# A change to a kernel

A Trainium2 kernel in raw Bass. Each change is traced through the code before it is run; then its result is given, and at the end why.

## The inputs

From the reference program:

~~~python
D_MODEL = 1024
BATCH = 1
SEQ = 512
DEPTH = 2
N_A = DEPTH // 2
N_B = DEPTH - N_A
POOL_WINDOWS = (2, 4, 8, 16)
N_GROUPS = len(POOL_WINDOWS)
GROUP_DIM = D_MODEL // N_GROUPS
N_HEADS = 8
HEAD_DIM = D_MODEL // (2 * N_HEADS)
V_DIM = 2 * HEAD_DIM
QK_WIDTH = N_HEADS * 2 * HEAD_DIM
V_WIDTH = N_HEADS * V_DIM
D_FF = 4 * D_MODEL
N_BUCKETS = 32
MAX_DISTANCE = 128
Q_BLOCK = 128
EPS = 1e-6
kernel_name = "yoco_pool_diffattn_hybrid"
_drawn_inputs = setup_inputs
def setup_inputs(seed: int = 0) -> dict:
    key = jax.random.key(seed)
    ks = jax.random.split(key, 24)
    f = jnp.float32
    nrm = lambda k, shape, sc: jax.random.normal(k, shape, f) * sc
    return {
        "x": nrm(ks[0], (BATCH, SEQ, D_MODEL), 1.0),
        "norm_mix": 1.0 + nrm(ks[1], (DEPTH, D_MODEL), 0.05),
        "norm_mlp": 1.0 + nrm(ks[2], (DEPTH, D_MODEL), 0.05),
        "pool_w": nrm(ks[3], (N_A, N_GROUPS, GROUP_DIM, GROUP_DIM), GROUP_DIM ** -0.5),
        "pool_scale": 1.0 + nrm(ks[4], (N_A, D_MODEL), 0.05),
        "kv_norm": 1.0 + nrm(ks[5], (D_MODEL,), 0.05),
        "w_kv": nrm(ks[6], (D_MODEL, QK_WIDTH + V_WIDTH), D_MODEL ** -0.5),
        "k_norm": 1.0 + nrm(ks[7], (HEAD_DIM,), 0.05),
        "rel_bias": nrm(ks[8], (N_BUCKETS, N_HEADS), 0.5),
        "w_q": nrm(ks[9], (N_B, D_MODEL, QK_WIDTH), D_MODEL ** -0.5),
        "q_norm": 1.0 + nrm(ks[10], (N_B, HEAD_DIM), 0.05),
        "lam_q1": nrm(ks[11], (N_B, HEAD_DIM), 0.1),
        "lam_k1": nrm(ks[12], (N_B, HEAD_DIM), 0.1),
        "lam_q2": nrm(ks[13], (N_B, HEAD_DIM), 0.1),
        "lam_k2": nrm(ks[14], (N_B, HEAD_DIM), 0.1),
        "subln": 1.0 + nrm(ks[15], (N_B, V_DIM), 0.05),
        "w_o": nrm(ks[16], (N_B, V_WIDTH, D_MODEL), V_WIDTH ** -0.5),
        "w_mlp_in": nrm(ks[17], (DEPTH, D_MODEL, D_FF), D_MODEL ** -0.5),
        "w_mlp_out": nrm(ks[18], (DEPTH, D_FF, D_MODEL), D_FF ** -0.5),
    }
def setup_inputs(seed=0):
    import zlib
    import numpy as np
    out = dict(_drawn_inputs(seed))
    spreads = {}
    factors = {'k_norm': 5.429,
     'q_norm': 5.02,
     'lam_k1': 3.189,
     'lam_q2': 3.628,
     'lam_k2': 5.322,
     'subln': 3.271}
    for name, (base, spread) in spreads.items():
        noise = np.random.default_rng([zlib.crc32(name.encode()), seed]).standard_normal(out[name].shape)
        drawn = base * np.exp(spread * noise) if base else spread * noise
        out[name] = __import__('jax').numpy.asarray(drawn.astype(out[name].dtype))
    for name, factor in factors.items():
        out[name] = (out[name] * factor).astype(out[name].dtype)
    return out
~~~

## The kernel

This version passes the check below. Parts that the changes do not touch are left out, as marked.

~~~python
import math
import numpy as np
import concourse.bass as bass
from concourse import mybir
from contextlib import ExitStack
D = 1024
S = 512
P = 128
KC = D // P
TT = S // P
WINDOWS = (2, 4, 8, 16)
G = len(WINDOWS)
GD = D // G
H = 8
HD = D // (2 * H)
FF = 4 * D
NB = 32
MAXD = 128
EPS = 1e-6
LAMBDA_INIT = 0.8 - 0.6 * math.exp(-0.3)
MASKED = -3.0e38
REL = 640
BAND = P + max(WINDOWS) - 1
UNIT = 2048
U_POOL = 0
U_MLP = (1, 53)
# ... lines 27 to 30 left out
HALF_CHUNKS = FF // P // 2
C_MIX, C_MLP, C_PSCALE, C_KV, C_QN, C_KN, C_SUB = 0, 16, 32, 40, 48, 49, 50
N_PARAM = 51
def distance_buckets():
    rel = np.arange(S - 1, -1, -1)
    exact = NB // 2
    nf = np.maximum(rel, 1).astype(np.float32)
# ... lines 38 to 46 stand in the diff
    with ctx:
        def sb(name, shape, dt=F32):
            return ctx.enter_context(nc.sbuf_tensor(name, shape, dt))
        def sem(name):
            return ctx.enter_context(nc.semaphore(name))
        xT = sb("xT", [P, KC, S])
        raw = [sb(f"raw{i}", [P, UNIT]) for i in range(2)]
        w_high_buf = [sb(f"w_high{i}", [P, UNIT], F32R) for i in range(2)]
        w_low_buf = [sb(f"w_low{i}", [P, UNIT], F32R) for i in range(2)]
        h_high_buf = sb("h_high_buf", [P, KC, S], F32R)
        h_low_buf = sb("h_low_buf", [P, KC, S], F32R)
        a_high_buf = sb("a_high_buf", [P, HALF_CHUNKS, S], F32R)
        a_low_buf = sb("a_low_buf", [P, HALF_CHUNKS, S], F32R)
        work = sb("work", [P, 11008])
        ident = sb("ident", [P, P])
        params = sb("params", [P, N_PARAM])
# ... lines 63 to 65 left out
        eps = sb("eps", [P, 1])
        qk_gain = sb("qk_gain", [P, 1])
        sub_gain = sb("sub_gain", [P, 1])
        rel_sb = sb("rel_sb", [NB, H])
        tok_ss = sb("tok_ss", [P, TT])
        tok_root = sb("tok_root", [P, TT])
# ... lines 72 to 74 left out
        lam_dots = sb("lam_dots", [P, 2])
        lam_exps = sb("lam_exps", [P, 2])
        neg_lam = sb("neg_lam", [P, 1])
        wait_cell = sb("wait_cell", [1, TT])
# ... lines 79 to 86 left out
        def region(at, n):
            return work[:, at:at + n]
# ... lines 89 to 93 left out
        p2_ring = [region(5376 + i * S, S) for i in range(2)]
        o_all = region(6400, H * S).rearrange("p (h t) -> p h t", h=H)
        rstd_bc = region(10496, S)
        relu_buf = [region(i * S, S) for i in range(2)]
        sq_buf = [region(1024 + i * S, S) for i in range(2)]
        ring = [region(2048 + i * S, S) for i in range(2)]
        ssum = region(3072, S)
        rexp = region(4096, S)
# ... lines 102 to 109 stand in the diff
        lam_sb = region(10624, 4 * HD).rearrange("p (v d) -> p v d", v=4)
        lam_junk = region(10880, HD)
# ... lines 112 to 117 stand in the diff
        AT_PLACE = [(0, 0), (1, 0), (2, 0), (1, 384)]
        AT_COLS = [512, 512, 256]
        bank = [ctx.enter_context(nc.psum_tensor(f"bank{i}", [P, S], F32)) for i in range(8)]
# ... lines 121 to 126 stand in the diff
        w_landed = [sem(f"w_landed{i}") for i in range(2)]
        bias_stored = sem("bias_stored")
        t_landed = sem("t_landed")
        out_stored = sem("out_stored")
        w_high = sem("w_high")
        w_low = sem("w_low")
        w_used = sem("w_used")
        consts_ready = sem("consts_ready")
        const_steps = sem("const_steps")
        params_turned = sem("params_turned")
        params_ready = sem("params_ready")
        bias_done = sem("bias_done")
        bias_rows_ready = sem("bias_rows_ready")
        tok_sq = sem("tok_sq")
        tok_rooted = sem("tok_rooted")
# ... lines 142 to 147 stand in the diff
        lam_exp = sem("lam_exp")
        lam_ready = sem("lam_ready")
        x_ready = sem("x_ready")
        h_high = sem("h_high")
        h_low = sem("h_low")
        norm_sq = sem("norm_sq")
        norm_sum = sem("norm_sum")
# ... lines 155 to 195 left out
        pv_done = sem("pv_done")
        o_copied = sem("o_copied")
        o_stat = sem("o_stat")
        o_rooted = sem("o_rooted")
        o_inverse = sem("o_inverse")
        o_spread = sem("o_spread")
        o_turned = sem("o_turned")
# ... lines 203 to 210 stand in the diff
        def landed(u0, i=0):
            count = 16 * (u0 // 2 + 1)
            if u0 % 2 and u0 >= U_WO:
                count += 16 * H + 16
            return count + 16 * i
        def head_landed(n):
            return 16 * (U_HEAD // 2) + 32 * (n + 1)
# ... lines 218 to 220 left out
        wo_v = w_o[0].rearrange("(k p) n -> p k n", p=P)
        win_v = [w_mlp_in[l].rearrange("(k p) n -> p k n", p=P) for l in range(2)]
        wout_v = [w_mlp_out[l].rearrange("(k p) n -> p k n", p=P) for l in range(2)]
        def tile3(t, k):
            return t[:, :].rearrange("p (k n) -> p k n", k=k)
        block = ctx.enter_context(nc.Block())
        @block.sync
# ... lines 228 to 234 stand in the diff
                slot_free(u)
                sp.dma_start(tile3(raw[s], KC), win_v[l][:, :, bass.ds(column, 2 * P)]).then_inc(w_landed[s], 16)
            def load_mlp(l):
# ... lines 238 to 244 stand in the diff
                        first = 0
                    with sp.Fori(first, 4) as i:
                        for j in range(2):
                            load_in(l, u0 + 2 * i + j, (u0 + j) % 2, half * 2048 + 512 * i + 256 * j)
                    for f in range(NF):
                        with sp.Fori(0, 2) as r:
                            for j in range(2):
                                u = u0 + 8 + 4 * f + j
                                slot_free(u + 2 * r)
                                sp.dma_start(tile3(raw[u % 2], 4),
                                             wout_v[l][:, bass.ds(half * HALF_CHUNKS + 8 * r + 4 * j, 4), f * S:(f + 1) * S])\
                                  .then_inc(w_landed[u % 2], 16)
            load_mlp(0)
            with sp.Fori(0, H) as n:
                slot_free(U_HEAD + 2 * n)
                sp.dma_start(tile3(raw[1][:, 0:1024], KC), wk_v[:, :, bass.ds(n * P, P)]).then_inc(w_landed[1], 16)
                sp.dma_start(tile3(raw[1][:, 1024:2048], KC), wq_v[:, :, bass.ds(n * P, P)]).then_inc(w_landed[1], 16)
                slot_free(U_HEAD + 1 + 2 * n)
                sp.dma_start(tile3(raw[0][:, 0:1024], KC), wk_v[:, :, bass.ds(D + n * P, P)]).then_inc(w_landed[0], 16)
            for f in range(NF):
                for q in range(2):
                    u = U_WO + 2 * f + q
                    slot_free(u)
                    if u == U_WO:
                        for b in range(2):
                            sp.dma_start(tile3(raw[1][:, b * 1024:(b + 1) * 1024], 2),
                                         wo_v[:, 2 * b:2 * b + 2, 0:S]).then_inc(w_landed[1], 16)
                    else:
                        sp.dma_start(tile3(raw[u % 2], 4), wo_v[:, 4 * q:4 * q + 4, f * S:(f + 1) * S])\
                          .then_inc(w_landed[u % 2], 16)
            load_mlp(1)
            for f in range(NF):
                for i in range(TT):
                    sp.wait_ge(y_copied[i % 2], 2 * f + i // 2 + 1)
                    sp.dma_start(out[0, i * P:(i + 1) * P, f * S:(f + 1) * S], out_sb[:, i, f * S:(f + 1) * S])\
                      .then_inc(out_stored, 16)
            sp.wait_ge(out_stored, 16 * NF * TT)
        @block.gpsimd
        def _(pool):
            steps = [0]
            def done(instruction):
                steps[0] += 1
                instruction.then_inc(const_steps, 1)
                pool.wait_ge(const_steps, steps[0])
            done(pool.memset(ident[:, :], 0.0))
            done(pool.affine_select(out=ident[:, :], in_=ident[:, :], compare_op=ALU.not_equal, fill=1.0, base=0,
                                    pattern=[[-1, P]], channel_multiplier=1))
            done(pool.memset(all_ones[:, :], 1.0))
            done(pool.memset(a_high_buf[:, 0, :].bitcast(F32), 0.0))
            done(pool.memset(all_halves[:, :], 0.5))
            done(pool.memset(group_ones[:, :], 0.0))
# ... lines 296 to 312 stand in the diff
            pool.wait_ge(w_used, U_HEAD)
            for q in (q_hi, q_lo):
                done(pool.memset(q[0][HD:P, :].bitcast(F32), 0.0))
                done(pool.memset(q[1][0:HD, :].bitcast(F32), 0.0))
            for h in range(H):
                if h:
                    pool.wait_ge(s_taken, 8 * h)
                pool.dma_start(bias_tile, bass.AP(tensor=scratch.tensor, offset=h * P * REL + P - 1, ap=[[REL - 1, P], [1, S]]))\
                    .then_inc(t_landed, 16)
        @block.scalar
        def _(act):
            def split_high(u, s, landed_count, cols=UNIT):
                act.wait_ge(w_landed[s], landed_count)
                if not isinstance(u, int) or u >= 2:
                    act.wait_ge(w_used, u - 1)
                act.activation(w_high_buf[s][:, 0:cols], raw[s][:, 0:cols], ACT.Copy).then_inc(w_high, 1)
            def input_high(dst, src, gain):
                act.activation(dst, src, ACT.Copy, scale=gain).then_inc(h_high, 1)
            def norm_squares(n):
                for c in range(KC):
                    if c >= 3:
                        act.wait_ge(norm_sum, 7 * n + c - 2)
                    act.activation(ssum if c == 0 else ring[(c - 1) % 2], xT[:, c, :], ACT.Square).then_inc(norm_sq, 1)
# ... lines 336 to 339 left out
            def prep_x(h_base, x_base, dst, gain):
                for c in range(KC):
                    act.wait_ge(x_ready, x_base + c + 1)
                    input_high(dst[:, c, :], xT[:, c, :], params[:, gain + c:gain + c + 1])
            def hidden(c, k):
                for j in range(2):
# ... lines 346 to 351 left out
                    act.wait_ge(z_squared, cc + 1)
                    act.activation(a_high_buf[:, bass.ds(kk, 1), :] if not isinstance(kk, int) else a_high_buf[:, kk, :],
                                   sq_buf[s], ACT.Copy).then_inc(a_high, 1)
            def mlp(l):
                for half in range(2):
                    u0, c0 = U_MLP[l] + 16 * half, 32 * l + 16 * half
                    first = 0
# ... lines 359 to 367 stand in the diff
                        for j in range(2):
                            split_high(u0 + 1 + j + 2 * i, (u0 + 1 + j) % 2, landed(u0 + 1 + j, i))
                            hidden(c0 + 2 * j + 4 * i, 2 * j + 4 * i)
                    for f in range(NF):
                        u = u0 + 8 + 4 * f + 1
                        if half == 1 and f == 1:
                            for q in range(3):
                                split_high(u + q, (u + q) % 2, landed(u + q))
                            if l == 0:
                                split_high(U_HEAD, 1, head_landed(0))
                        else:
# ... lines 379 to 413 stand in the diff
                act.wait_ge(kf_ready, n + 1)
                act.activation(ksq, kf, ACT.Square).then_inc(kq_sq, 1)
            def project_q(n):
                act.wait_ge(qf_ready, n + 1)
                act.activation(qsq, qf, ACT.Square).then_inc(kq_sq, 1)
            def kq_roots(n):
                act.wait_ge(kq_stat, n + 1)
                act.activation(kq_root_buf[:, :], I[3][:, 0:16], ACT.Sqrt, scale=1.0 / HD, bias=eps[:, 0:1]).then_inc(kq_rooted, 1)
            def kq_highs(n):
                act.wait_ge(kn_ready, n + 1)
                act.activation(k_hi, kf, ACT.Copy).then_inc(kq_high, 1)
                act.wait_ge(qn_ready, n + 1)
                for c in range(2):
                    r = slice(c * HD, (c + 1) * HD)
                    act.activation(q_hi[c][r, :], qf[r, :], ACT.Copy, scale=qk_gain[r, 0:1]).then_inc(kq_high, 1)
            def v_highs(n):
                act.wait_ge(v_turned, n + 1)
                act.activation(v_hi, I[2][:, :], ACT.Copy).then_inc(v_high, 1)
            def exps(h):
                for i in range(TT):
                    act.wait_ge(max_ready, 4 * h + i + 1)
                    for c in range(2):
                        t = p1(i) if c == 0 else p2_ring[i % 2][:, 0:P * (i + 1)]
                        act.activation(t, t, ACT.Exp, bias=neg_max[:, 2 * i + c:2 * i + c + 1],
                                       accum_out=row_sum[:, 2 * i + c:2 * i + c + 1]).then_inc(exp_done, 1)
            def at_highs(h):
                act.wait_ge(at_done, h + 1)
                for b in range(3):
                    act.activation(a_high_buf[:, 12 + b, 0:AT_COLS[b]], O[b][:, 0:AT_COLS[b]], ACT.Copy).then_inc(at_high, 1)
            def o_roots(m, b):
                act.wait_ge(o_stat, m + 1)
                act.activation(o_root_buf[:, :], b[:, 16:16 + 2 * TT], ACT.Sqrt, scale=1.0 / HD, bias=eps[:, 0:1]).then_inc(o_rooted, 1)
            def o_copies(h):
                act.wait_ge(pv_done, h + 1)
                act.activation(of, O[3][:, :], ACT.Copy).then_inc(o_copied, 1)
                act.activation(osq, O[3][:, :], ACT.Square).then_inc(o_copied, 1)
# ... lines 450 to 504 left out
        def _(dve):
            def f32(t):
                return t.bitcast(F32)
            def split_low(u, s, cols=UNIT):
                dve.wait_ge(w_high, u + 1)
                dve.tensor_tensor(w_low_buf[s][:, 0:cols], raw[s][:, 0:cols], f32(w_high_buf[s][:, 0:cols]), ALU.subtract)\
                   .then_inc(w_low, 1)
            def input_low(dst, src, gain, high):
                dve.scalar_tensor_tensor(dst, src, gain, f32(high), ALU.mult, ALU.subtract).then_inc(h_low, 1)
            def prep_x(h_base, hi, lo, gain):
                for c in range(KC):
                    dve.wait_ge(h_high, h_base + c + 1)
                    input_low(lo[:, c, :], xT[:, c, :], params[:, gain + c:gain + c + 1], hi[:, c, :])
            def norm_sums(n):
                for c in range(1, KC):
# ... lines 520 to 522 left out
                    dve.tensor_tensor(ssum, ssum, ring[(c - 1) % 2], ALU.add).then_inc(norm_sum, 1)
            def norm_finish(n):
# ... lines 525 to 530 left out
                dve.tensor_copy(rstd_bc, O[2][:, :]).then_inc(rstd_ready, 1)
                dve.wait_ge(rstd_ready, n + 1)
            def hidden(u, n_in, c, k, odd):
                for j in range(2):
# ... lines 535 to 537 left out
                    else:
                        dve.wait_ge(w_used, u + 1)
# ... lines 540 to 544 left out
                    hi = a_high_buf[:, kk, :] if isinstance(kk, int) else a_high_buf[:, bass.ds(kk, 1), :]
                    lo = a_low_buf[:, kk, :] if isinstance(kk, int) else a_low_buf[:, bass.ds(kk, 1), :]
                    dve.tensor_tensor(lo, sq_buf[j], f32(hi), ALU.subtract).then_inc(a_low, 1)
            def mlp(l):
                for half in range(2):
                    u0, c0 = U_MLP[l] + 16 * half, 32 * l + 16 * half
                    n0 = 16 * l + 8 * half
                    first = 0
# ... lines 553 to 561 stand in the diff
                        for j in range(2):
                            split_low(u0 + 1 + j + 2 * i, (u0 + 1 + j) % 2)
                            hidden(u0 + j + 2 * i, n0 + j + 2 * i, c0 + 2 * j + 4 * i, 2 * j + 4 * i, j)
                    for f in range(NF):
                        last_phase = l == 1 and half == 1 and f == 1
                        if last_phase:
                            for q in range(3):
                                split_low(u0 + 13 + q, (u0 + 13 + q) % 2)
# ... lines 570 to 575 left out
                        for m in range(4):
                            if m < 3:
                                dve.wait_ge(out_done, OUT_MLP[l] + 6 * half + 3 * f + m + 1)
                            else:
                                dve.wait_ge(w_used, u0 + 8 + 4 * f + 4)
                            dve.tensor_tensor(xT[:, 4 * f + m, :], xT[:, 4 * f + m, :], O[m][:, :], ALU.add).then_inc(x_ready, 1)
            def copy_result(f):
                for i in (1, 3):
# ... lines 584 to 624 stand in the diff
                dve.tensor_tensor(kf, I[0][:, :], rstd_bc, ALU.mult).then_inc(kf_ready, 1)
            def take_q(n):
                dve.wait_ge(w_used, U_HEAD + 1 + 2 * n)
                dve.tensor_tensor(qf, I[1][:, :], rstd_bc, ALU.mult).then_inc(qf_ready, 1)
            def take_v(n):
                dve.wait_ge(w_used, U_HEAD + 2 + 2 * n)
                dve.tensor_tensor(vf, I[2][:, :], rstd_bc, ALU.mult).then_inc(vf_ready, 1)
            def kq_inverses(n):
# ... lines 633 to 635 left out
                for b, (dst, s) in enumerate(((ksq, k_spread), (qsq, q_spread))):
                    dve.tensor_copy(dst.rearrange("p (g d) -> p g d", d=HD),
                                    kq_rstd_buf[:, 8 * b:8 * b + 8].unsqueeze(2).to_broadcast([P, 8, HD])).then_inc(s, 1)
            def kq_norms(n):
                dve.wait_ge(k_turned, n + 1)
                dve.tensor_tensor(kf, kf, I[0][:, :], ALU.mult).then_inc(kn_ready, 1)
                dve.wait_ge(q_turned, n + 1)
                dve.tensor_tensor(qf, qf, I[1][:, :], ALU.mult).then_inc(qn_ready, 1)
            def kq_lows(n):
                dve.wait_ge(kq_high, 3 * n + 1)
                dve.tensor_tensor(k_lo, kf, f32(k_hi), ALU.subtract).then_inc(kq_low, 1)
                for c in range(2):
                    r = slice(c * HD, (c + 1) * HD)
                    dve.wait_ge(kq_high, 3 * n + 2 + c)
                    dve.scalar_tensor_tensor(q_lo[c][r, :], qf[r, :], qk_gain[r, 0:1], f32(q_hi[c][r, :]),
                                             ALU.mult, ALU.subtract).then_inc(kq_low, 1)
            def v_lows(n):
                dve.wait_ge(v_high, n + 1)
                dve.tensor_tensor(v_lo, I[2][:, :], f32(v_hi), ALU.subtract).then_inc(v_low, 1)
            def scores(h, i):
# ... lines 656 to 659 left out
                for c in range(2):
                    j = 2 * i + c
                    t = p1(i) if c == 0 else p2_ring[i % 2][:, 0:P * (i + 1)]
                    dve.tensor_tensor_reduce(out=t, in0=O[j % 4][:, 0:P * (i + 1)], in1=bias_tile[:, P * (3 - i):S],
                                             scale=1.0, scalar=MASKED, op0=ALU.add, op1=ALU.max,
                                             accum_out=row_max[:, j:j + 1]).then_inc(s_taken, 1)
                dve.wait_ge(s_taken, 8 * h + 2 * i + 2)
                dve.tensor_scalar(neg_max[:, 2 * i:2 * i + 2], row_max[:, 2 * i:2 * i + 2], -1.0, None, ALU.mult).then_inc(max_ready, 1)
            def combine(h, i):
# ... lines 669 to 672 left out
                dve.tensor_scalar(t2, t2, row_inv[:, 2 * i + 1:2 * i + 2], neg_lam[:, 0:1], ALU.mult, ALU.mult).then_inc(second_scaled, 1)
                dve.wait_ge(second_scaled, 4 * h + i + 1)
                dve.scalar_tensor_tensor(p1(i), p1(i), row_inv[:, 2 * i:2 * i + 1], t2, ALU.mult, ALU.add).then_inc(a_ready, 1)
# ... lines 676 to 773 left out
        def _(pe):
            def product(acc, w_hi, w_lo, m_hi, m_lo, start, stop):
                pe.matmul(acc, w_hi, m_hi, start=start, stop=False)
                pe.matmul(acc, w_hi, m_lo, start=False, stop=False)
                return pe.matmul(acc, w_lo, m_hi, start=False, stop=stop)
# ... lines 779 to 790 left out
            def in_unit(u, s, c, odd, h_base=None, hooks=(None, None)):
                pe.wait_ge(w_low, u + 1)
                for j in range(2):
# ... lines 794 to 799 left out
                    for kc in range(KC):
                        if h_base is not None and j == 0:
                            pe.wait_ge(h_low, h_base + kc + 1)
                        w_hi, w_lo = column(s, kc * 2 * P + j * P)
                        last = product(acc[:, :], w_hi, w_lo, h_high_buf[:, kc, :], h_low_buf[:, kc, :], kc == 0, kc == KC - 1)
                    last.then_inc(in_first if j == 0 else w_used, 1)
            def out_unit(u, s, q, n_units, acc, inputs, ready, x_wait):
                pe.wait_ge(w_low, u + 1)
                for kk in range(4):
                    k = 4 * q + kk
                    ready(k)
                    for m in range(4):
                        if k == 0:
                            x_wait(m)
                        w_hi, w_lo = column(s, kk * S + m * P)
# ... lines 815 to 817 left out
                last.then_inc(w_used, 1)
            def mlp(l):
                for half in range(2):
                    u0, c0 = U_MLP[l] + 16 * half, 32 * l + 16 * half
# ... lines 822 to 834 left out
                    for f in range(NF):
                        def x_wait(m):
                            pe.wait_ge(x_ready, X_MLP[l] + 8 * half + 4 * f + m + 1 - 4)
                        for q in range(4):
                            u = u0 + 8 + 4 * f + q
                            out_unit(u, u % 2, q, 4, O, inputs, ready, x_wait)
                            if l == 1 and half == 1 and f == 1 and q == 0:
                                turn_result(0)
            def turn_result(f):
                pe.wait_ge(x_ready, X_MLP[1] + 8 + 4 * f + 4)
                for i in range(TT):
                    if f:
                        pe.wait_ge(y_copied[i % 2], i // 2 + 1)
                    for m in range(4):
# ... lines 849 to 865 stand in the diff
                if c >= 4:
                    pe.wait_ge(h_low, c - 3)
# ... lines 868 to 892 stand in the diff
                    if ready is not None:
                        pe.wait_ge(h_low, ready + kc + 1)
                    w_hi, w_lo = column(s, at + kc * P)
                    last = product(acc[:, :], w_hi, w_lo, hi[:, kc, :], lo[:, kc, :], kc == 0, kc == KC - 1)
                if done is not None:
                    last.then_inc(done, 1)
# ... lines 899 to 910 left out
            def turn(src, b, ready, n, done):
# ... lines 912 to 914 left out
                last.then_inc(done, 1)
            def scores(h, first):
# ... lines 917 to 920 left out
                for j in range(2 * TT):
# ... lines 922 to 925 left out
                    product(O[j % 4][:, 0:n], q_hi[c][:, q], q_lo[c][:, q], k_hi[:, 0:n], k_lo[:, 0:n], True, True).then_inc(s_done, 1)
# ... lines 927 to 943 left out
            pe.wait_ge(w_low, U_HEAD + 1)
            project(U_HEAD, 1, 0, I[0], h_high_buf, h_low_buf, k_proj, ready=H_K)
            project(U_HEAD, 1, 1024, I[1], a_high_buf, a_low_buf, w_used, ready=H_Q)
            norm_stats(NORM_KV)
            norm_turn(NORM_KV)
            pe.wait_ge(w_low, U_HEAD + 2)
            project(U_HEAD + 1, 0, 0, I[2], h_high_buf, h_low_buf, w_used)
            kq_stats(0)
# ... lines 952 to 958 stand in the diff
                pe.wait_ge(w_low, U_HEAD + 1 + 2 * n)
                project(None, 1, 0, I[0], h_high_buf, h_low_buf, k_proj)
                project(None, 1, 1024, I[1], a_high_buf, a_low_buf, w_used)
                turn_probs(h)
                pe.wait_ge(w_low, U_HEAD + 2 + 2 * n)
                pe.wait_ge(v_low, n)
                project(None, 0, 0, I[2], h_high_buf, h_low_buf, None, range(0, 4))
# ... lines 966 to 983 left out
            pe.wait_ge(v_low, H)
            def wo_part(u, q, f, kks):
                acc = I if f == 0 else O
                for kk in kks:
                    k = 4 * q + kk
                    pe.wait_ge(h_low, H_O + k + 1)
                    for m in range(4):
                        if k == 0 and f == 0 and m == 3:
                            pe.wait_ge(o_rooted, H - 1)
                        w_hi, w_lo = column(u % 2, kk * S + m * P)
# ... lines 994 to 997 left out
            pe.wait_ge(w_low, U_WO + 1)
            wo_part(U_WO, 0, 0, range(4)).then_inc(w_used, 1)
            turn(osq, O[3], o_spread, last_h - 1, o_turned)
            turn_probs(last_h)
            pe.wait_ge(w_low, U_WO + 2)
# ... lines 1003 to 1009 left out
            wo_part(U_WO + 1, 1, 0, [3]).then_inc(w_used, 1)
            for q in range(2):
                pe.wait_ge(w_low, U_WO + 3 + q)
                wo_part(U_WO + 2 + q, q, 1, range(4)).then_inc(w_used, 1)
            mlp(1)
            turn_result(1)
_INS = ["x", "norm_mix", "norm_mlp", "pool_w", "pool_scale", "kv_norm", "w_kv", "k_norm", "rel_bias", "w_q", "q_norm",
        "lam_q1", "lam_k1", "lam_q2", "lam_k2", "subln", "w_o", "w_mlp_in", "w_mlp_out"]
def kernel(**inputs):
    import concourse.bacc as bacc
    from concourse.bass_utils import run_bass_kernel_spmd
# ... lines 1021 to 1026 stand in the diff
    r = run_bass_kernel_spmd(nc, [{f"in_{n}_dram": a for n, a in arrays.items()}], core_ids=[0])
    return r.results[0]["out_0_dram"]
~~~

## The check

Each version is built for the chip and then run in the instruction-level simulator with its race detector on. The run must end, and the outputs must be finite and agree with the reference within bounds. A version can fail by a data race, a semaphore race, a deadlock, NaN or inf, wrong values, a read of memory that it has not written, or a refusal by the build. The simulator fills memory that was never written with NaN and refuses most reads of bytes that still belong to an earlier tile.

## Change 1, to the kernel above

~~~diff
--- before.py
+++ after.py
@@ -38,9 +38,18 @@
     large = exact + (np.log(nf / np.float32(exact)) / np.float32(math.log(MAXD / exact)) * np.float32(NB - exact)).astype(np.int32)
     bucket = np.where(rel < exact, rel, np.minimum(large, NB - 1))
     return (np.arange(NB)[:, None] == bucket[None, :]).astype(np.float32)
+def pooling_bands():
+    bands = np.zeros((P, 2, G, BAND), np.float32)
+    for g, w in enumerate(WINDOWS):
+        for p in range(P):
+            for n in range(p, min(p + w, BAND)):
+                bands[p, 0, g, n] = np.float32(1) / np.float32(min(w, n + 1))
+                bands[p, 1, g, n] = np.float32(1) / np.float32(w)
+            bands[p, :, g, p] -= np.float32(1)
+    return bands
 def build_program(nc, x, norm_mix, norm_mlp, pool_w, pool_scale, kv_norm, w_kv, k_norm, rel_bias,
                   w_q, q_norm, lam_q1, lam_k1, lam_q2, lam_k2, subln, w_o, w_mlp_in, w_mlp_out,
-                  bucket_rows, out):
+                  bucket_rows, bands, out):
     F32, F32R = mybir.dt.float32, mybir.dt.float32r
     ALU, ACT = mybir.AluOpType, mybir.ActivationFunctionType
     ctx = ExitStack()
@@ -102,8 +111,7 @@
         out_sb = region(6400, TT * D).rearrange("p (i d) -> p i d", i=TT)
         x_tok = region(0, TT * D).rearrange("p (i d) -> p i d", i=TT)
         h_tok = region(4096, TT * D).rearrange("p (i d) -> p i d", i=TT)
-        band_first = region(8192, G * BAND).rearrange("p (g n) -> p g n", g=G)
-        band_rest = region(8192 + G * BAND, G * BAND).rearrange("p (g n) -> p g n", g=G)
+        band_sb = region(8192, 2 * G * BAND).rearrange("p (f g n) -> p f g n", f=2, g=G)
         param_rows = region(9344, P)
         bucket_sb = region(9472, S)
         bias_rows = region(9984, REL)
@@ -112,6 +120,8 @@
         P1_AT = [0, 128, 384, 768]
         def p1(i):
             return p1_all[:, P1_AT[i]:P1_AT[i] + P * (i + 1)]
+        m_high_buf, m_low_buf = a_high_buf[:, KC:2 * KC, :], a_low_buf[:, KC:2 * KC, :]
+        ACT_CHUNKS, DVE_CHUNKS = (4, 5, 6, 7, 0), (1, 2, 3)
         k_hi, k_lo = a_high_buf[:, 8, :], a_low_buf[:, 8, :]
         q_hi, q_lo = [a_high_buf[:, 9 + c, :] for c in range(2)], [a_low_buf[:, 9 + c, :] for c in range(2)]
         v_hi, v_lo = a_high_buf[:, 11, :], a_low_buf[:, 11, :]
@@ -121,6 +131,7 @@
         O, I = bank[0:4], bank[4:8]
         scratch = nc.dram_tensor("bias_by_distance", (H, P, REL), F32, kind="Internal").ap()
         x_landed = [sem(f"x_landed{i}") for i in range(TT)]
+        bands_landed = sem("bands_landed")
         params_landed = sem("params_landed")
         lam_landed = sem("lam_landed")
         bias_in_landed = sem("bias_in_landed")
@@ -142,6 +153,7 @@
         tok_inverse = sem("tok_inverse")
         h_tok_ready = sem("h_tok_ready")
         xt_done = sem("xt_done")
+        xt_copied = sem("xt_copied")
         mix_done = sem("mix_done")
         pool_done = sem("pool_done")
         lam_dot = sem("lam_dot")
@@ -203,8 +215,9 @@
         o_ready = sem("o_ready")
         y_turned = sem("y_turned")
         y_copied = [sem(f"y_copied{i}") for i in range(2)]
-        BAND_STEPS = 8 + sum(8 + w - 1 for w in WINDOWS)
-        X_POOL, X_MLP, X_WO = 8, (16, 40), 32
+        CONST_STEPS = 8
+        X_POOL = len(DVE_CHUNKS)
+        X_MLP, X_WO = (X_POOL + 8, X_POOL + 32), X_POOL + 24
         H_POOL, H_MLP, H_K, H_Q, H_O = 0, (8, 40), 16, 24, 32
         OUT_MLP, OUT_WO = (0, 18), 12
         NORM_MLP, NORM_KV = (0, 2), 1
@@ -228,7 +241,22 @@
         def _(sp):
             for i in range(TT):
                 sp.dma_start(x_tok[:, i, :], x[0, i * P:(i + 1) * P, :]).then_inc(x_landed[i], 16)
+            sp.dma_start(band_sb, bands).then_inc(bands_landed, 16)
+            sp.dma_start(param_rows[0:16, :], norm_mix.rearrange("l (k p) -> (l k) p", p=P)).then_inc(params_landed, 16)
+            sp.dma_start(param_rows[16:32, :], norm_mlp.rearrange("l (k p) -> (l k) p", p=P)).then_inc(params_landed, 16)
+            sp.dma_start(param_rows[32:40, :], pool_scale[0].rearrange("(k p) -> k p", p=P)).then_inc(params_landed, 16)
+            sp.dma_start(param_rows[40:48, :], kv_norm.rearrange("(k p) -> k p", p=P)).then_inc(params_landed, 16)
+            sp.dma_start(param_rows[48:49, :].rearrange("a (c d) -> a c d", c=2), q_norm[0:1, :].unsqueeze(1).to_broadcast([1, 2, HD]))\
+              .then_inc(params_landed, 16)
+            sp.dma_start(param_rows[49:50, :].rearrange("a (c d) -> a c d", c=2),
+                         k_norm.rearrange("(a d) -> a d", a=1).unsqueeze(1).to_broadcast([1, 2, HD])).then_inc(params_landed, 16)
+            sp.dma_start(param_rows[50:51, :], subln[0:1, :]).then_inc(params_landed, 16)
             sp.dma_start(raw[0][:, :].rearrange("p (g k n) -> p g k n", g=G, k=GD // P), pool_v).then_inc(w_landed[0], 16)
+            sp.dma_start(tile3(raw[1], KC), win_v[0][:, :, 0:2 * P]).then_inc(w_landed[1], 16)
+            sp.dma_start(bucket_sb[0:NB, :], bucket_rows).then_inc(bias_in_landed, 16)
+            sp.dma_start(rel_sb[:, :], rel_bias).then_inc(bias_in_landed, 16)
+            for v, lam in enumerate((lam_q1, lam_k1, lam_q2, lam_k2)):
+                sp.dma_start(lam_sb[:, v, :], lam[0:1, :].to_broadcast([P, HD])).then_inc(lam_landed, 16)
             def slot_free(u):
                 sp.wait_ge(w_low, u - 1)
             def load_in(l, u, s, column):
@@ -238,7 +266,6 @@
                 for half in range(2):
                     u0 = U_MLP[l] + 16 * half
                     if l == 0 and half == 0:
-                        sp.dma_start(tile3(raw[1], KC), win_v[l][:, :, 0:2 * P]).then_inc(w_landed[1], 16)
                         load_in(l, u0 + 1, 0, 2 * P)
                         first = 1
                     else:
@@ -296,17 +323,9 @@
             done(pool.memset(group_ones[0:HD, 0:1], 1.0))
             done(pool.memset(group_ones[HD:P, 1:2], 1.0))
             pool.memset(eps[:, :], EPS).then_inc(consts_ready, 1)
-            for g, w in enumerate(WINDOWS):
-                for b in (band_first, band_rest):
-                    done(pool.memset(b[:, g, :], 1.0 / w))
-                for n in range(w - 1):
-                    done(pool.memset(band_first[:, g, n:n + 1], 1.0 / (n + 1)))
-                for b in (band_first, band_rest):
-                    done(pool.affine_select(out=b[:, g, :], in_=b[:, g, :], compare_op=ALU.is_ge, fill=0.0, base=0,
-                                            pattern=[[1, BAND]], channel_multiplier=-1))
-                    done(pool.affine_select(out=b[:, g, :], in_=b[:, g, :], compare_op=ALU.is_ge, fill=0.0, base=w - 1,
-                                            pattern=[[-1, BAND]], channel_multiplier=1))
-                    done(pool.tensor_tensor(b[:, g, 0:P], b[:, g, 0:P], ident[:, :], ALU.subtract))
+            pool.wait_ge(w_high, 2)
+            pool.wait_ge(w_low, 1)
+            pool.tensor_tensor(w_low_buf[1][:, :], raw[1][:, :], w_high_buf[1][:, :].bitcast(F32), ALU.subtract).then_inc(w_low, 1)
             pool.wait_ge(bias_rows_ready, 2)
             pool.dma_start(scratch, bias_rows[0:H, :].unsqueeze(1).to_broadcast([H, P, REL])).then_inc(bias_stored, 16)
             pool.wait_ge(bias_stored, 16)
@@ -359,9 +378,9 @@
                     if half == 0:
                         split_high(u0 + 1, (u0 + 1) % 2, landed(u0 + 1))
                         norm_squares(NORM_MLP[l])
+                        split_high(u0 + 2, u0 % 2, landed(u0 + 2))
                         norm_root_step(NORM_MLP[l])
                         hidden(c0, 0)
-                        split_high(u0 + 2, u0 % 2, landed(u0 + 2))
                         hidden(c0 + 2, 2)
                         first = 1
                     with act.Fori(first, 4) as i:
@@ -379,35 +398,31 @@
                             with act.Fori(0, 2) as r:
                                 for j in range(2):
                                     split_high(u + j + 2 * r, (u + j) % 2, landed(u + j, r))
-            act.dma_start(param_rows[0:16, :], norm_mix.rearrange("l (k p) -> (l k) p", p=P)).then_inc(params_landed, 16)
-            act.dma_start(param_rows[16:32, :], norm_mlp.rearrange("l (k p) -> (l k) p", p=P)).then_inc(params_landed, 16)
-            act.dma_start(param_rows[32:40, :], pool_scale[0].rearrange("(k p) -> k p", p=P)).then_inc(params_landed, 16)
-            act.dma_start(param_rows[40:48, :], kv_norm.rearrange("(k p) -> k p", p=P)).then_inc(params_landed, 16)
-            for c in range(2):
-                act.dma_start(param_rows[48:49, c * HD:(c + 1) * HD], q_norm[0:1, :]).then_inc(params_landed, 16)
-                act.dma_start(param_rows[49:50, c * HD:(c + 1) * HD], k_norm.rearrange("(a d) -> a d", a=1)).then_inc(params_landed, 16)
-            act.dma_start(param_rows[50:51, :], subln[0:1, :]).then_inc(params_landed, 16)
-            act.dma_start(bucket_sb[0:NB, :], bucket_rows).then_inc(bias_in_landed, 16)
-            act.dma_start(rel_sb[:, :], rel_bias).then_inc(bias_in_landed, 16)
-            for v, lam in enumerate((lam_q1, lam_k1, lam_q2, lam_k2)):
-                act.dma_start(lam_sb[:, v, :], lam[0:1, :].to_broadcast([P, HD])).then_inc(lam_landed, 16)
+            act.wait_ge(consts_ready, 1)
+            act.activation(tok_root[:, 0:1], eps[:, :], ACT.Sqrt).then_inc(tok_sq, 1)
             for i in range(TT):
                 act.wait_ge(x_landed[i], 16)
                 act.activation(h_tok[:, i, :], x_tok[:, i, :], ACT.Square, accum_out=tok_ss[:, i:i + 1]).then_inc(tok_sq, 1)
-            act.wait_ge(tok_sq, TT)
-            act.wait_ge(consts_ready, 1)
+            act.wait_ge(tok_sq, TT + 1)
             act.activation(tok_root[:, :], tok_ss[:, :], ACT.Sqrt, scale=1.0 / D, bias=eps[:, 0:1]).then_inc(tok_rooted, 1)
+            act.wait_ge(xt_done, TT)
+            for n, c in enumerate(ACT_CHUNKS):
+                if n == TT:
+                    act.wait_ge(params_turned, 1)
+                    act.activation(params[:, :], I[0][:, 0:N_PARAM], ACT.Copy).then_inc(params_ready, 1)
+                act.activation(xT[:, c, :], bank[c][:, :], ACT.Copy).then_inc(xt_copied, 1)
             split_high(0, 0, 16)
             act.wait_ge(params_ready, 1)
             for c in range(KC):
                 act.wait_ge(mix_done, c + 1)
-                input_high(h_high_buf[:, c, :], I[c % 4][:, :], params[:, C_MIX + c:C_MIX + c + 1])
-            split_high(1, 1, 16)
+                input_high(m_high_buf[:, c, :], I[c % 4][:, :], params[:, C_MIX + c:C_MIX + c + 1])
+                if c == 4:
+                    split_high(1, 1, 16)
+                if c == 6:
+                    act.wait_ge(bias_done, 1)
+                    act.activation(bias_rows[0:H, 0:S], O[0][0:H, :], ACT.Copy).then_inc(bias_rows_ready, 1)
             act.wait_ge(lam_dot, 2)
             act.activation(lam_exps[:, :], lam_dots[:, :], ACT.Exp).then_inc(lam_exp, 1)
-            act.wait_ge(bias_done, 1)
-            act.activation(bias_rows[0:H, 0:S], O[0][0:H, :], ACT.Copy).then_inc(bias_rows_ready, 1)
-            act.wait_ge(w_used, 1)
             prep_x(H_MLP[0], X_POOL, h_high_buf, C_MLP)
             mlp(0)
             def project(n):
@@ -553,9 +568,9 @@
                     if half == 0:
                         split_low(u0 + 1, (u0 + 1) % 2)
                         norm_sums(NORM_MLP[l])
+                        split_low(u0 + 2, u0 % 2)
                         norm_finish(NORM_MLP[l])
                         hidden(u0, n0, c0, 0, 0)
-                        split_low(u0 + 2, u0 % 2)
                         hidden(u0 + 1, n0 + 1, c0 + 2, 2, 1)
                         first = 1
                     with dve.Fori(first, 4) as i:
@@ -584,41 +599,43 @@
                     dve.wait_ge(y_turned, 4 * f + i + 1)
                     dve.tensor_copy(out_sb[:, i, f * S:(f + 1) * S], I[i][:, :]).then_inc(y_copied[1], 1)
             dve.memset(bias_rows[0:H, S:REL], MASKED).then_inc(bias_rows_ready, 1)
-            dve.wait_ge(lam_landed, 64)
-            for b in range(2):
-                dve.tensor_tensor_reduce(out=lam_junk, in0=lam_sb[:, 2 * b, :], in1=lam_sb[:, 2 * b + 1, :], scale=1.0, scalar=0.0,
-                                         op0=ALU.mult, op1=ALU.add, accum_out=lam_dots[:, b:b + 1]).then_inc(lam_dot, 1)
-                dve.wait_ge(lam_dot, b + 1)
-            dve.wait_ge(params_turned, 1)
-            dve.tensor_copy(params[:, :], I[3][:, 0:N_PARAM]).then_inc(params_ready, 1)
-            dve.wait_ge(params_ready, 1)
-            dve.tensor_scalar(qk_gain[:, :], params[:, C_QN:C_QN + 1], params[:, C_KN:C_KN + 1], HD ** -0.5, ALU.mult, ALU.mult)
-            dve.tensor_scalar(sub_gain[:, :], params[:, C_SUB:C_SUB + 1], 1.0 - LAMBDA_INIT, None, ALU.mult).then_inc(params_ready, 1)
             dve.wait_ge(tok_rooted, 1)
             dve.reciprocal(tok_rstd[:, :], tok_root[:, :]).then_inc(tok_inverse, 1)
             dve.wait_ge(tok_inverse, 1)
             for i in range(TT):
                 dve.tensor_scalar(h_tok[:, i, :], x_tok[:, i, :], tok_rstd[:, i:i + 1], None, ALU.mult).then_inc(h_tok_ready, 1)
-            for c in range(KC):
-                dve.wait_ge(xt_done, c + 1)
-                dve.tensor_copy(xT[:, c, :], O[c % 4][:, :]).then_inc(x_ready, 1)
+            dve.wait_ge(xt_done, TT)
+            for c in DVE_CHUNKS:
+                dve.tensor_copy(xT[:, c, :], bank[c][:, :]).then_inc(x_ready, 1)
             split_low(0, 0)
+            dve.wait_ge(params_ready, 1)
             for c in range(KC):
                 dve.wait_ge(h_high, H_POOL + c + 1)
-                input_low(h_low_buf[:, c, :], I[c % 4][:, :], params[:, C_MIX + c:C_MIX + c + 1], h_high_buf[:, c, :])
-            split_low(1, 1)
+                input_low(m_low_buf[:, c, :], I[c % 4][:, :], params[:, C_MIX + c:C_MIX + c + 1], m_high_buf[:, c, :])
+                if c == 4:
+                    dve.wait_ge(lam_landed, 64)
+                    for b in range(2):
+                        dve.tensor_tensor_reduce(out=lam_junk, in0=lam_sb[:, 2 * b, :], in1=lam_sb[:, 2 * b + 1, :], scale=1.0,
+                                                 scalar=0.0, op0=ALU.mult, op1=ALU.add, accum_out=lam_dots[:, b:b + 1]).then_inc(lam_dot, 1)
+                        dve.wait_ge(lam_dot, b + 1)
+            dve.tensor_scalar(qk_gain[:, :], params[:, C_QN:C_QN + 1], params[:, C_KN:C_KN + 1], HD ** -0.5, ALU.mult, ALU.mult)
+            dve.tensor_scalar(sub_gain[:, :], params[:, C_SUB:C_SUB + 1], 1.0 - LAMBDA_INIT, None, ALU.mult).then_inc(params_ready, 1)
+            dve.wait_ge(xt_copied, len(ACT_CHUNKS))
+            for c in range(KC + 1):
+                if c < KC:
+                    if c < KC - 1:
+                        dve.wait_ge(pool_done, c + 1)
+                    else:
+                        dve.wait_ge(w_used, 1)
+                    dve.scalar_tensor_tensor(xT[:, c, :], O[c % 4][:, :], params[:, C_PSCALE + c:C_PSCALE + c + 1], xT[:, c, :],
+                                             ALU.mult, ALU.add).then_inc(x_ready, 1)
+                if c >= 1:
+                    dve.wait_ge(x_ready, X_POOL + c)
+                    dve.wait_ge(h_high, H_MLP[0] + c)
+                    input_low(h_low_buf[:, c - 1, :], xT[:, c - 1, :], params[:, C_MLP + c - 1:C_MLP + c], h_high_buf[:, c - 1, :])
             dve.wait_ge(lam_exp, 1)
             dve.tensor_scalar(neg_lam[:, :], lam_exps[:, 1:2], lam_exps[:, 0:1], -LAMBDA_INIT, ALU.subtract, ALU.add).then_inc(lam_ready, 1)
-            for c in range(KC):
-                if c < KC - 1:
-                    dve.wait_ge(pool_done, c + 1)
-                else:
-                    dve.wait_ge(w_used, 1)
-                dve.scalar_tensor_tensor(xT[:, c, :], I[c % 4][:, :], params[:, C_PSCALE + c:C_PSCALE + c + 1], xT[:, c, :],
-                                         ALU.mult, ALU.add).then_inc(x_ready, 1)
-            dve.wait_ge(x_ready, X_MLP[0])
             dve.wait_ge(bias_stored, 16)
-            prep_x(H_MLP[0], h_high_buf, h_low_buf, C_MLP)
             mlp(0)
             def take_k(n):
                 dve.wait_ge(k_proj, n + 1)
@@ -849,17 +866,15 @@
                         last = pe.transpose(I[i][:, m * P:(m + 1) * P], xT[:, 4 * f + m, i * P:(i + 1) * P], ident[:, :])
                     last.then_inc(y_turned, 1)
             pe.wait_ge(consts_ready, 1)
-            pe.wait_ge(params_landed, 16 * 9)
-            pe.transpose(I[3][:, 0:N_PARAM], param_rows[0:N_PARAM, :], ident[0:N_PARAM, 0:N_PARAM]).then_inc(params_turned, 1)
             for i in range(TT):
                 pe.wait_ge(x_landed[i], 16)
-            for c in range(KC):
-                if c >= 4:
-                    pe.wait_ge(x_ready, c - 3)
-                for i in range(TT):
-                    last = pe.transpose(O[c % 4][:, i * P:(i + 1) * P], x_tok[:, i, c * P:(c + 1) * P], ident[:, :])
+                for c in range(KC):
+                    last = pe.transpose(bank[c][:, i * P:(i + 1) * P], x_tok[:, i, c * P:(c + 1) * P], ident[:, :])
                 last.then_inc(xt_done, 1)
-            pe.wait_ge(const_steps, BAND_STEPS)
+            pe.wait_ge(params_landed, 16 * 7)
+            pe.wait_ge(xt_copied, 1)
+            pe.transpose(I[0][:, 0:N_PARAM], param_rows[0:N_PARAM, :], ident[0:N_PARAM, 0:N_PARAM]).then_inc(params_turned, 1)
+            pe.wait_ge(bands_landed, 16)
             pe.wait_ge(params_ready, 1)
             pe.wait_ge(h_tok_ready, TT)
             for c in range(KC):
@@ -868,25 +883,27 @@
                 pe.matmul(I[c % 4][:, :], a_high_buf[:, 0, 0:P], a_high_buf[:, 0, :], start=True, stop=False)
                 for i in range(TT):
                     n = min(BAND, S - i * P)
-                    b = (band_first if i == 0 else band_rest)[:, c // (KC // G), 0:n]
-                    last = pe.matmul(I[c % 4][:, i * P:i * P + n], h_tok[:, i, c * P:(c + 1) * P], b, start=False, stop=i == TT - 1)
+                    last = pe.matmul(I[c % 4][:, i * P:i * P + n], h_tok[:, i, c * P:(c + 1) * P],
+                                     band_sb[:, min(i, 1), c // (KC // G), 0:n], start=False, stop=i == TT - 1)
                 last.then_inc(mix_done, 1)
-            pe.wait_ge(bias_in_landed, 32)
-            pe.wait_ge(x_ready, 5)
-            pe.matmul(O[0][0:H, :], rel_sb[:, :], bucket_sb[0:NB, :], start=True, stop=True).then_inc(bias_done, 1)
+                if c == 5:
+                    pe.wait_ge(bias_in_landed, 32)
+                    pe.wait_ge(xt_copied, len(ACT_CHUNKS))
+                    pe.matmul(O[0][0:H, :], rel_sb[:, :], bucket_sb[0:NB, :], start=True, stop=True).then_inc(bias_done, 1)
             pe.wait_ge(w_low, 1)
+            pe.wait_ge(bias_rows_ready, 2)
             for c in range(KC):
                 g, d = c // (KC // G), c % (KC // G)
                 if c < 4:
-                    pe.wait_ge(h_low, max(2 * g + 2, 5 + c))
+                    pe.wait_ge(x_ready, max(c, 1))
                 else:
                     pe.wait_ge(x_ready, X_POOL + c - 3)
+                pe.wait_ge(h_low, H_POOL + 2 * g + 2)
                 for kc in range(GD // P):
                     w_hi, w_lo = column(0, (2 * g + kc) * GD + d * P)
-                    last = product(I[c % 4][:, :], w_hi, w_lo, h_high_buf[:, 2 * g + kc, :], h_low_buf[:, 2 * g + kc, :],
+                    last = product(O[c % 4][:, :], w_hi, w_lo, m_high_buf[:, 2 * g + kc, :], m_low_buf[:, 2 * g + kc, :],
                                    kc == 0, kc == GD // P - 1)
                 last.then_inc(pool_done if c < KC - 1 else w_used, 1)
-            pe.wait_ge(x_ready, X_POOL + KC - 3)
             mlp(0)
             def project(u, s, at, acc, hi, lo, done, chunks=range(KC), ready=None):
                 for kc in chunks:
@@ -952,7 +969,7 @@
             turn(ksq, I[0], k_spread, 0, k_turned)
             turn(qsq, I[1], q_spread, 0, q_turned)
             turn(vf, I[2], vf_ready, 0, v_turned)
-            pe.wait_ge(const_steps, BAND_STEPS + 4)
+            pe.wait_ge(const_steps, CONST_STEPS + 4)
             def head(h, first):
                 n = h + 1
                 scores(h, first)
@@ -1021,6 +1038,7 @@
     nc = bacc.Bacc("TRN2", target_bir_lowering=False, num_devices=1)
     arrays = {name: np.ascontiguousarray(inputs[name]) for name in _INS}
     arrays["bucket_rows"] = distance_buckets()
+    arrays["bands"] = pooling_bands()
     args = [nc.dram_tensor(f"in_{n}_dram", a.shape, mybir.dt.from_np(a.dtype), kind="ExternalInput").ap() for n, a in arrays.items()]
     out = nc.dram_tensor("out_0_dram", (1, S, D), mybir.dt.float32, kind="ExternalOutput").ap()
     build_program(nc, *args, out)
~~~

### Trace

1. Hunks in order.
   - `pooling_bands` builds [128, 2, 4, 143] on the host; `bands` joins the signature before `out`.
   - `band_sb` replaces two band regions of `work`.
   - `m_high_buf`/`m_low_buf` alias chunks 8..15 of `a_high_buf`/`a_low_buf`; chunk lists are added.
   - Semaphores `bands_landed` and `xt_copied` are new; `CONST_STEPS`, `X_POOL`, `X_MLP` and `X_WO` change.
   - SP takes the bands, parameter, bias and lambda loads; the unit 1 load moves out of `load_mlp`.
   - Pool loses the band building and gains the low split of unit 1.
   - ACT and DVE split unit `u0 + 2` before the norm root/finish.
   - The ACT, DVE and PE prologues are reordered: transposes use all 8 banks, pooling products move from `I` to `O`.

2. Bands. BAND = 128 + 15 = 143, so `band_sb` takes 2·4·143 = 1144 columns, 8192..9336, below `param_rows` at 9344. The old fill gave 1/(n+1) for n < w−1 and 1/w afterwards, on 0 ≤ n−p < w, less the identity. `min(w, n + 1)` gives the same, and `min(i, 1)` picks first or rest. `arrays` appends `bucket_rows`, then `bands`, matching the signature. PE waits `bands_landed` 16.

3. Parameter loads. The seven are norm_mix, norm_mlp, pool_scale, kv_norm, q_norm, k_norm and subln; PE waits `16 * 7`. Rows 48 and 49 come from [1, 2, 64] sources with a repeated middle dim. The Trainium skill's DMA page lets a source repeat, and each destination element is named once. The destination steps inside one partition.

4. Constants. Pool's `done` calls before `eps`: two on ident, all_ones, a_high chunk 0, all_halves, three on group_ones: 8. The four later q memsets make 12 = `CONST_STEPS + 4`. The removed PE wait on `BAND_STEPS` also covered the zero chunk; `consts_ready` is raised after all eight were waited for, and PE waits it first.

5. Token statistics. The extra Sqrt writes `tok_root[:, 0:1]` and raises `tok_sq` to 1; four Squares bring 5. `act.wait_ge(tok_sq, TT + 1)` precedes the full write of `tok_root`, so both that overwrite and the read of `tok_ss` are ordered.

6. Transposes. Trip i writes columns 128i..128i+127 of banks 0..7; ACT and DVE read only after `xt_done` 4, so no bank is read while PE fills it. ACT copies 4, 5, 6, 7 (`xt_copied` 1..4), then params, then 0 (5). PE writes params to `I[0]` = bank 4 after `xt_copied` 1. ACT needs `params_turned` only at n = 4, so no cycle forms. PE's first mix waits `params_ready` 1, which follows the four copies of banks 4..7 on ACT and the params copy. All four `I` banks are free.

7. Mix. For c ≥ 4 the printed wait is `pe.wait_ge(h_low, c - 3)`: at c = 4, one low is done, so `I[0]` has been read by ACT and DVE. c = 7 waits 4. The zero operand is chunk 0; `m_high_buf` writes chunks 8..15, so no overlap. After c = 5 the bias matmul writes `O[0]` behind `xt_copied` 5, which covers ACT's copy of bank 0. ACT waits `bias_done` at c = 6 after `mix_done` 7; PE issues bias before mix 6, so no cycle forms.

8. Pooling products. c = 0 writes `O[0]` after `bias_rows_ready` 2, which needs both its increments. c = 1, 2, 3 wait `x_ready` 1, 2, 3, matching DVE copies of banks 1, 2, 3. c = 4 waits 4, the DVE add from `O[0]`; c = 7 waits 7. Does the DVE add read chunk 1 before DVE's own copy has landed? `pool_done` 2 comes from a PE product that waited `x_ready` 1, so the copy is complete; chunks 2 and 3 follow likewise. ACT's chunks are covered by `xt_copied` 5.

9. Counts. `x_ready`: 3 copies, 8 adds = 11 = `X_MLP[0]`; 16 from MLP 0 = 27 = `X_WO`; 8 from w_o = 35 = `X_MLP[1]`. DVE at c = 8 waits `x_ready` 11 and `h_high` 16 and writes chunk 7. `params_ready` gets its second increment only after DVE waited for the first.

10. Removed waits before `mlp(0)`. ACT's `w_used` 1 guarded `h_high_buf`; pooling now reads `m_*`, so it is not needed. PE's `x_ready` wait guarded `I`; pooling now uses `O`. The first MLP product waits `h_low` 9, which follows all eight mix lows on DVE, so `I` is free. MLP writes to chunks 8..15 follow later PE products and hence the pooling reads. `ring` and `ssum` overlay `x_tok`, whose PE and DVE reads precede `mix_done`.

11. Pool's split of unit 1. It waits `w_high` 2 and `w_low` 1, so raw[1] and w_high_buf[1] are ready. Operands are SBUF only, legal for GpSimd. SP refills raw[1] for unit 3 at `w_low` 2, after which PE may also read.

12. Can DVE's increment for unit 2 replace Pool's? `split_low` waits only `w_high` 3, which rests on `w_used` 1 and `w_landed[0]`; neither follows Pool's subtract. But DVE passes `dve.wait_ge(bias_stored, 16)` first. That comes from Pool's DMA, issued after the subtract. The Trainium skill's PSUM page calls the GpSimd queue strict FIFO, and the DMA page says the Q7 cores generate these descriptors. The GPSIMD page also warns that consecutive Pool instructions are no barrier between cores, so a core may reach the descriptor work while another still subtracts. The DMA must then write scratch and return, and it also waits `bias_rows_ready` 2, two ACT stages after `w_high` 2. The order comes through Pool's queue and not a completion wait: the likeliest weak point, not a certain fault.

13. Moved split in `mlp`. For l = 0 ACT now runs `split_high(3, 1)`, which waits `w_used` 2, before `norm_root_step`; DVE waits `w_high` 4 before `norm_finish`. A cycle would need PE to await the root inside unit 1. PE's hook placement is left out. Squares and sums are issued before the moved splits, so statistics can proceed. Unit 2's earlier split is already ahead of the norm. Nothing printed closes a cycle. Slot 1 of `w_high_buf` is guarded by `w_used` 2.

14. Deadlock in the prologue. ACT's split of unit 1 waits only `w_landed[1]`; `lam_dot` needs DVE at c = 4, which needs `h_high` 5, already issued. Pool then DMAs after `bias_rows_ready`, and DVE's `bias_stored` is met. All waits advance.

15. Weighing. Counts, banks and aliases close. Riskiest is Pool's write of w_low_buf[1] with its shared `w_low` increment; the line that holds it is `dve.wait_ge(bias_stored, 16)`, given Pool's queue order. Second is the unseen hook placement. The forecast is a pass, with a semaphore race on `w_low` as the main alternative.

Verdict before the run: it passes the check (chance of passing: 66 in 100).

### Result

The version failed with a semaphore race.

~~~text
SemaphoreRace: DVE (I-1540) increments semaphore 114:w_low from 2 to 3 and is not ordered after SP (I-6139)'s wait for it >= 2, which can be met by Pool (I-517) (incremented it to 2) and also by this update: on hardware the wait may pass after either.
~~~

## Trying a fix

Step 12 found it: Pool's subtract (I-517) takes w_low to 2, but `bias_stored` proves no completion of it. DVE (I-1540), 2 to 3, is unordered with SP's wait >= 2 (I-6139). DVE must wait for Pool's increment itself before unit 2's `split_low`.

~~~diff
--- before.py
+++ after.py
@@ -637,4 +637,5 @@
             dve.tensor_scalar(neg_lam[:, :], lam_exps[:, 1:2], lam_exps[:, 0:1], -LAMBDA_INIT, ALU.subtract, ALU.add).then_inc(lam_ready, 1)
             dve.wait_ge(bias_stored, 16)
+            dve.wait_ge(w_low, 2)
             mlp(0)
             def take_k(n):
~~~

Before DVE's new wait only its own unit 0 split and Pool's unit 1 split raise `w_low`, so 2 proves both complete. The increment to 3 then follows every increment that SP's wait counted. Pool's subtract needs `w_high` 2 and `w_low` 1, both already issued, so no cycle forms there. The remaining risk is a fault hidden so far, chiefly ACT's wait for `w_used` 2 before the norm root, which rests on left-out hooks. Chance of passing: 85 in 100.

The patched version passed the check.

The run confirms that `dve.wait_ge(w_low, 2)` removes the race and that nothing behind it fails in this check; the patched version was not run on a chip. The patch cures the fault and keeps Pool's split. It gives up only DVE's freedom to start unit 2's split before Pool's subtract completes. The same wait on Pool, between the subtract and the bias DMA, would let `bias_stored` carry the order.

## Why change 1 failed

An increment that a wait did not count is safe when ordered after the wait or after the increments it counted; a count does not say who added it. Before the change, DVE made the printed `w_low` increments in program order.

For a chip the case is unclear: by the Trainium skill's GPSIMD page, completion does not hold back the next Pool instruction. No chip run shows whether the DMA's latency hides this.

The trace in hindsight. Step 12 went wrong in its weighing. It asked the right question, then let `dve.wait_ge(bias_stored, 16)` carry the order. The subtract's only signal is `.then_inc(w_low, 1)`, and the next Pool lines wait for `bias_rows_ready` and `bias_stored`. The step quoted the GPSIMD page's warning, then relied on queue order and elapsed ACT stages.

Step 11 stated that SP refills `raw[1]` at `w_low` 2 without listing who could supply that 2. Setting `sp.wait_ge(w_low, u - 1)` with u = 3 beside the two incrementing engines would have shown that DVE's next increment follows neither SP's wait nor Pool's increment.

Step 15 therefore ranked a real race as an alternative to a pass. Its second concern, the hook placement of step 13, was not a fault: the patched version leaves those lines unchanged and passed the check.

To carry over. When a change moves one increment of a counting semaphore to another engine, list every wait on that count and check that the other engine's next increment is ordered after each wait it could meet, or after the increments that the wait counts. A later DMA's completion on the Pool queue does not by itself stand for the completion of an earlier Pool compute instruction.
